# A change to a kernel

A Trainium2 kernel in raw Bass. Each change is traced through the code before it is run; then its result is given, and at the end why.

## The inputs

From the reference program:

~~~python
D_MODEL = 1024
BATCH = 1
SEQ = 512
DEPTH = 1
DEC_BATCH = 8
DEC_SEQ = 4
PAST_LEN = 256
PAGE_SIZE = 128
D_RNN = D_MODEL
RNN_BLOCKS = 16
RNN_BLOCK_W = D_RNN // RNN_BLOCKS
CONV_W = 4
LRU_C = 8.0
N_HEADS = 8
HEAD_DIM = 64
ATT_W = N_HEADS * HEAD_DIM
IDX_HEADS = 8
IDX_DIM = 64
TOPK_MAX = 256
QBLOCK = 128
N_BUCKETS = 32
MAX_DISTANCE = 128
D_FF = ((-(-8 * D_MODEL // 3) + 255) // 256) * 256
P_DIM = 256
EPS = 1e-6
IN_WIDTHS = (D_RNN, D_RNN, ATT_W, ATT_W, ATT_W, IDX_HEADS * IDX_DIM, IDX_DIM, IDX_HEADS, D_MODEL, D_MODEL)
D_IN = sum(IN_WIDTHS)
kernel_name = 'hybrid_rglru_dsa_decoder_step'
~~~

The reference program's inputs, by name, type and shape:

~~~text
x_prompt: float32 [1, 512, 1024]
x_sample: float32 [8, 4, 1024]
p_prompt: float32 [1, 1, 512, 256]
p_sample: float32 [1, 8, 4, 256]
cache_k: float32 [1, 20, 128, 8, 64]
cache_v: float32 [1, 20, 128, 8, 64]
cache_idx_k: float32 [1, 20, 128, 64]
state_rglru_h: float32 [1, 8, 1024]
state_conv: float32 [1, 8, 3, 1024]
page_table: int32 [8, 2]
rel_bias: float32 [32, 8]
norm_mix: float32 [1, 1024]
w_in: float32 [1, 1024, 6216]
conv_w: float32 [1, 4, 1024]
conv_b: float32 [1, 1024]
w_rg_a: float32 [1, 16, 64, 64]
b_rg_a: float32 [1, 1024]
w_rg_x: float32 [1, 16, 64, 64]
b_rg_x: float32 [1, 1024]
lru_lambda: float32 [1, 1024]
w_rnn_out: float32 [1, 1024, 1024]
w_att_out: float32 [1, 512, 1024]
w_o: float32 [1, 1024, 1024]
norm_ffn: float32 [1, 1024]
w_ffn_gate: float32 [1, 1024, 2816]
w_ffn_up: float32 [1, 1024, 2816]
w_ffn_down: float32 [1, 2816, 1024]
norm_ple: float32 [1, 1024]
w_ple_gate: float32 [1, 1024, 1024]
w_ple_proj: float32 [1, 256, 1024]
norm_final: float32 [1024]
~~~

## The kernel

This version passes the check below. Parts that the changes do not touch are left out, as marked.

~~~python
from contextlib import ExitStack
import numpy as np
import concourse.bass as bass
from concourse import mybir
F32 = mybir.dt.float32
F32R = mybir.dt.float32r
I32 = mybir.dt.int32
ALU = mybir.AluOpType
ACT = mybir.ActivationFunctionType
P = 128
D = 1024
DC = D // P
SEQ = 512
NB = 8
NJ = 4
NS = NB * NJ
T = SEQ + NS
HT = T // 2
TT = SEQ // P
NH = 8
HD = 64
ATT = NH * HD
HP = NH // 2
# ... lines 24 to 41 left out
RING = 4
# ... lines 43 to 51 left out
R_MIX, R_FFN, R_PLE, R_FIN, R_CW, R_CB, R_BA, R_BX, R_LAM, R_SC, R_SH = 0, 1, 2, 3, 4, 8, 9, 10, 11, 12, 36
NR = 44
C_CP, C_CS, C_HP, C_HS, NC = 0, 3, 27, 28, 36
W_AT = dict(xr=0, gr=D, q=2 * D, k=2 * D + ATT, v=2 * D + 2 * ATT, iq=2 * D + 3 * ATT,
            ik=2 * D + 4 * ATT, ga=2 * D + 4 * ATT + HD + NH, gb=3 * D + 4 * ATT + HD + NH)
def plan_tiles():
# ... lines 58 to 66 left out
    for j in range(DC):
        tiles += [w_in("ga", j), square("rnn", j, "w_rnn_out", "y")]
    for j in range(DC):
        tiles += [w_in("gb", j), square("att", j, "w_att_out", "o", HP)]
    tiles += [square("wo", j, "w_o", "m") for j in range(DC)]
    tiles += [square("pp", j, "w_ple_proj", "p", PD // P) for j in range(DC)]
    for f0, fn in FFN_HALVES:
        for f in range(f0, f0 + fn):
            tiles += [square("gate", f, "w_ffn_gate", "h"), square("up", f, "w_ffn_up", "h")]
        half = fn // 2
        for j in range(DC):
            tiles.append(("down", j, [("w_ffn_down", f0 + half * k, half, P * j, P, "f", half * k)
# ... lines 79 to 82 left out
UNITS = [(t, k, u) for t, (_, _, us) in enumerate(TILES) for k, u in enumerate(us)]
FIRST = {}
for _n, (_t, _k, _u) in enumerate(UNITS):
    FIRST.setdefault(TILES[_t][:2] if TILES[_t][0] != "down" else ("down", TILES[_t][1], UNITS[_n][2][1] >= FA), _n)
FIRST_TILE = {}
for _t, (_k, _j, _u) in enumerate(TILES):
    FIRST_TILE.setdefault(_k, _t)
NTH = {}
for _t, (_k, _j, _u) in enumerate(TILES):
# ... lines 92 to 97 stand in the diff
    jobs += ["ik"] + [("idx", s) for s in range(NH * (TT - 1))] + ["iwcol", "sidx"]
    jobs += [("kout", t) for t in range(TT + 1)]
    for b in range(NB):
        jobs += [("kts", b, 0), ("kts", b, 1)]
    jobs += [("vout", t) for t in range(TT + 1)] + [("smask", 0), ("smask", 1)]
    for c in range(DC):
# ... lines 104 to 111 stand in the diff
        jobs += [("y", t, 0), ("y", t, 1)]
    return jobs
AUX = {name: n for n, name in enumerate(plan_aux())}
def bias_onehot():
    n = np.maximum(LMAX - np.arange(LW), 0)
# ... lines 117 to 122 left out
def hybrid_decoder_step(nc, a, o):
# ... lines 124 to 126 left out
    def place(name, shape, dt=F32, over=None, plus=0):
        size = 4 * int(np.prod(shape[1:]))
        if over is None:
            spot[name] = free[0]
            free[0] += (size + 31) // 32 * 32
        else:
            spot[name] = spot[over] + plus
        assert spot[name] + size <= 229344, (name, spot[name] + size - 229344)
        return nc.alloc_sbuf_tensor_at(name, shape, dt, offset=spot[name])
    wraw = place("wraw", [P, RING, UC, P])
    whi = place("whi", [P, RING, UC, P], F32R)
    wlo = place("wlo", [P, RING, UC, P], F32R)
# ... lines 139 to 146 left out
    iqT = place("iqT", [P, HP, T])
    ikw = place("ikw", [P, T])
    ik2 = place("ik2", [P, T])
    score = [None] + [place(f"score{i}", [P, P * (i + 1)]) for i in range(1, TT)]
    score_s = place("score_s", [NS, SK + 8])
    mask0 = place("mask0", [P, P])
# ... lines 153 to 156 left out
    vtok_s = place("vtok_s", [NS, ATT])
    lru = place("lru", [P, 8, DC])
    stat = place("stat", [P, 64])
# ... lines 160 to 164 left out
    xtok = place("xtok", [P, TT + 1, D], F32, "act_hi")
# ... lines 166 to 169 left out
    prm = place("prm", [NR, D], F32, "act_lo", 17408)
    onehot = place("onehot", [NBUCK, LW], F32, "act_lo", 21504)
    relb = place("relb", [NBUCK, NH], F32, "act_lo", 24064)
    junk = place("junk", [P, D], F32, "iqT")
    diag = place("diag", [P, TT + 1, P], F32, "iqT", 4096)
# ... lines 175 to 190 left out
    bias_s = place("bias_s", [P, SK], F32, "ikw")
    bias_n = place("bias_n", [P, NJ], F32, "ikw", 1152)
    bd = place("bd", [P, DC, 2, P], F32, "iqT")
    line = 4 * (EXT + 5)
    xe = [place(f"xe{i}", [P, EXT], F32, "x", line * i) for i in range(2)]
    xc = [place(f"xc{i}", [P, EO], F32, "x", line * (2 + i)) for i in range(2)]
    rq = place("rq", [P, EO], F32, "x", line * 4)
    ig = place("ig", [P, EO], F32, "x", line * 5)
    sq = place("sq", [P, EO], F32, "x", line * 6)
# ... lines 200 to 209 stand in the diff
    p_lo = place("p_lo", [P, PD // P, T], F32R, "ikw")
    ptok = place("ptok", [P, TT + 1, PD], F32, "qT")
    pp = place("pp", [P, DC, T], F32, "qT")
    sqacc = place("sqacc", [P, T], F32, "iqT")
    sqt = [place(f"sqt{i}", [P, T], F32, "iqT", 2176 * (1 + i)) for i in range(2)]
    rb = place("rb", [P, T], F32, "iqT", 2176 * 3)
    ytok = place("ytok", [P, TT + 1, D], F32, "h_hi")
    psD = nc.alloc_psum_tensor("psD", [P, 4, 512], F32)
    psX = [nc.alloc_psum_tensor(f"psX{i}", [P, 512], F32)[:] for i in range(4)]
    lines_d = nc.dram_tensor("bias_lines", [NH, P, LW], F32, kind="Internal").ap()
    x_d = nc.dram_tensor("x_saved", [P, DC * T], F32, kind="Internal").ap()
    ctx = ExitStack()
    with ctx:
# ... lines 223 to 226 left out
        w_loaded = sems("w_loaded", RING)
        w_hi, w_lo, w_used = sem("w_hi"), sem("w_lo"), sem("w_used")
        tile_read = sems("tile_read", 2)
# ... lines 230 to 232 left out
        kpg_in, th_in, p_in, x_back = sems("kpg_in", 2), sems("th_in", 2), sem("p_in"), sem("x_back")
        ik_dup, lines_saved, x_saved = sem("ik_dup"), sem("lines_saved"), sem("x_kept")
        out_done, ktok_out = sem("out_done"), sems("ktok_out", 2)
# ... lines 236 to 242 left out
        topk_ok, mask_ok = sem("topk_ok"), sem("mask_ok")
# ... lines 244 to 247 left out
        yt_ok, y_hi, y_lo = sem("yt_ok"), sem("y_hi"), sem("y_lo")
        tm_ok, exp_ok, p_ok, tr_done = sem("tm_ok"), sem("exp_ok"), sem("p_ok"), sem("tr_done")
# ... lines 250 to 252 left out
        def tiles_of(kind):
            return [t for t, (k, _, _) in enumerate(TILES) if k == kind]
        def acc(t):
            s = 2 * (t % 2)
            return psD[:, s:s + 2, 0:HT]
        def two(ap):
            return ap.rearrange("p (a b) -> p a b", a=2)
        def seqs(ap):
            return ap.rearrange("p (b c) -> p b c", c=ST)
        def bank(job):
            return psX[AUX[job] % 2]
        def got_tile(eng, t):
            eng.wait_ge(w_used, LAST_UNIT[t] + 1)
        def got_job(eng, job):
            eng.wait_ge(aux_done, AUX[job] + 1)
        def read_job(ins, job):
            return ins.then_inc(aux_read[AUX[job] % 2], 1)
        def read_tile(ins, t):
            return ins.then_inc(tile_read[t % 2], 1)
        def job_read(eng, job):
            n = AUX[job]
            eng.wait_ge(aux_read[n % 2], n // 2 + 1)
        def tile_is_read(eng, kind, j, last=False):
            t = NTH[(kind, j, last)]
            eng.wait_ge(tile_read[t % 2], t // 2 + 1)
# ... lines 278 to 282 left out
                tile_is_read(eng, "wo", c)
# ... lines 284 to 287 left out
        U = {k: FIRST[(k, 0)] for k in ("iq", "ik", "q", "k", "v", "xr", "ga", "gb", "wo", "pp", "pg")}
# ... lines 289 to 291 left out
        def _(sp):
            def load(n):
# ... lines 294 to 296 left out
                if n >= RING:
                    sp.wait_ge(w_lo, n - RING + 1)
                src = a[w][0, P * r0:P * (r0 + rc), c0:c0 + cc].rearrange("(c p) n -> p c n", p=P)
                sp.dma_start(wraw[:, n % RING, 0:rc, 0:cc], src).then_inc(w_loaded[n % RING], 16)
# ... lines 301 to 329 left out
            sp.dma_start(x_d, x[:].rearrange("p c t -> p (c t)")).then_inc(x_saved, 16)
# ... lines 331 to 333 left out
            for n in range(RING, 8):
                load(n)
            tile_is_read(sp, "ik", 0)
            sp.dma_start(ik2[HD:P, :], ikw[0:HD, :]).then_inc(ik_dup, 16)
            load(8)
            job_read(sp, "ik")
            sp.dma_start(o["idx_k_prompt"][0, 0].rearrange("(t p) d -> p t d", p=P),
                         iktok[:, 0:TT, 0:HD]).then_inc(out_done, 16)
            sp.dma_start(o["idx_k_sample"][0].rearrange("b j d -> (b j) d"),
                         iktok[0:NS, TT, 0:HD]).then_inc(out_done, 16)
# ... lines 344 to 358 left out
            for g, w in enumerate(("w_rg_a", "w_rg_x")):
# ... lines 360 to 378 left out
            for t in range(TT + 1):
# ... lines 380 to 382 left out
                sp.dma_start(dst, vtok[:, t, :] if t < TT else vtok_s[:]).then_inc(out_done, 16)
            load(25)
            load(26)
            for b in range(2, NB):
                load(25 + b)
                sp.wait_ge(spv_b, b - 1)
# ... lines 389 to 402 stand in the diff
                src = bass.AP(tensor=lines_d.tensor, offset=LW * P * h + P - 1, ap=[[LW - 1, P], [1, SEQ]])
                sp.dma_start(th[h % 2][:], src).then_inc(th_in[h % 2], 16)
                if h >= 1:
# ... lines 406 to 411 stand in the diff
            sp.wait_ge(pv_done, STEPS)
            sp.dma_start(ptok[:, 0:TT, :], a["p_prompt"][0, 0].rearrange("(t p) d -> p t d", p=P)).then_inc(p_in, 16)
            sp.dma_start(ptok[0:NS, TT, :], a["p_sample"][0].rearrange("b j d -> (b j) d")).then_inc(p_in, 16)
            while n < U["wo"] + 4:
                load(n)
                n += 1
            sp.wait_ge(m_t, DC)
            sp.dma_start(x[:].rearrange("p c t -> p (c t)"), x_d).then_inc(x_back, 16)
            while n < len(UNITS):
                load(n)
                n += 1
            for t in range(TT + 1):
# ... lines 424 to 428 left out
                sp.dma_start(dst, ytok[0:rows, t, :]).then_inc(out_done, 16)
            sp.wait_ge(out_done, 16 * (2 + TT + 1 + 4 + TT + 1))
            sp.wait_ge(ktok_out[0], 16 * 3)
            sp.wait_ge(ktok_out[1], 16 * 2)
            sp.wait_ge(x_saved, 16)
        @block.scalar
        def _(act):
# ... lines 436 to 441 left out
            def round_weights(n):
                if n >= len(UNITS):
                    return
                _, _, (_, _, rc, _, cc, _, _) = UNITS[n]
                act.wait_ge(w_loaded[n % RING], 16 * (n // RING + 1))
                if n >= RING:
                    act.wait_ge(w_used, n - RING + 1)
                sc.copy(whi[:, n % RING, 0:rc, 0:cc], wraw[:, n % RING, 0:rc, 0:cc]).then_inc(w_hi, 1)
            def norm_hi(k, c):
                act.wait_ge(n_t, DC * k + c + 1)
                if k and c == 0:
                    act.wait_ge(w_used, h_last[k])
                sc.copy(h_hi[:, c, :], hmul[c % 2][:]).then_inc(n_hi, 1)
            def root(dst, src, signal):
                sc.activation(dst, src, ACT.Sqrt).then_inc(signal, 1)
            for t in range(TT + 1):
# ... lines 458 to 463 left out
                sc.activation(junk[0:rows, :], xtok[0:rows, t, :], ACT.Square,
                              accum_out=stat[0:rows, t:t + 1]).then_inc(sq_done, 1)
            got_job(act, "prm")
            read_job(sc.copy(prmT[:], bank("prm")[:, 0:DC * NR].rearrange("p (c r) -> p c r", r=NR)), "prm")
            got_job(act, "xs")
            read_job(sc.copy(x[:, :, SEQ:T], bank("xs")[:, 0:DC * NS].rearrange("p (c s) -> p c s", s=NS)), "xs")
# ... lines 470 to 477 left out
            sc.activation(lru[:, 1, :], lru[:, 0, :], ACT.Exp, scale=-1.0).then_inc(lru_a, 1)
# ... lines 479 to 528 left out
            for kind, dst, scale in (("q", qT, HD ** -0.5), ("k", kT, 1.0), ("v", vT, 1.0)):
                for t in tiles_of(kind):
# ... lines 531 to 535 left out
                    if kind == "v" and j == 0:
                        act.wait_ge(x_saved, 16)
# ... lines 538 to 567 left out
            def conv_line(c, t):
# ... lines 569 to 576 left out
                sc.copy(seqs(xe[s][:, S0:EXT])[:, :, 0:CW - 1],
                        prmT[:, c, R_SC:R_SH].rearrange("p (b i) -> p b i", b=NB)).then_inc(xe_ok, 1)
                sc.copy(xe[s][:, CW - 1:CW - 1 + HT], ps[:, 0, :]).then_inc(xe_ok, 1)
                sc.copy(xe[s][:, CW - 1 + HT:S0], ps[:, 1, 0:SEQ - HT]).then_inc(xe_ok, 1)
                read_tile(sc.copy(seqs(xe[s][:, S0:EXT])[:, :, CW - 1:ST],
                                  ps[:, 1, SEQ - HT:HT].rearrange("p (b j) -> p b j", j=NJ)), t)
                act.wait_ge(xe_ok, 3 * (c + 1))
                tile_is_read(act, "xr", c)
                if c >= 2:
                    act.wait_ge(u_ok, c - 1)
                sc.activation(xc[s][:], xe[s][:, 0:EO], ACT.Identity, scale=prmT[:, c, R_CW:R_CW + 1],
                              bias=prmT[:, c, R_CB:R_CB + 1]).then_inc(tap0, 1)
            def gates(c):
                if c >= 1:
                    act.wait_ge(hs_ok, c)
                for g, dst in ((0, rq), (1, ig)):
                    for k in range(2):
                        job = ("gate", c, g, k)
                        got_job(act, job)
                        read_job(sc.activation(dst[:, EH * k:EH * (k + 1)], bank(job)[:, 0:EH], ACT.Tanh, scale=0.5,
                                               bias=lru[:, 4 + g, c:c + 1]), job)
                    if g == 0:
                        job_read(act, ("gate", c, 0, 0))
                        job_read(act, ("gate", c, 0, 1))
                        sc.activation(rq[:], rq[:], ACT.Tanh, scale=lru[:, 3, c:c + 1],
                                      bias=lru[:, 3, c:c + 1]).then_inc(q_lru, 1)
            def gelu_path(c, t):
                got_tile(act, t)
                if c >= 2:
                    act.wait_ge(yt_ok, c - 1)
                elif c == 0:
                    job_read(act, ("smask", 1))
                read_tile(sc.activation(two(gel[c % 2][:]), acc(t), ACT.Gelu_apprx_tanh), t)
# ... lines 610 to 614 left out
            def y_upper(c):
                act.wait_ge(yt_ok, c + 1)
                sc.copy(act_hi[:, c, :], hmul[c % 2][:]).then_inc(y_hi, 1)
            act.wait_ge(lru_v, 1)
            for c in range(DC):
# ... lines 620 to 622 left out
                conv_line(c, FIRST_TILE["xr"] + 2 * c)
# ... lines 624 to 627 left out
                round_weights(n + RING)
                if c >= 1:
                    y_upper(c - 1)
                gelu_path(c, FIRST_TILE["gr"] + 2 * c)
                round_weights(n + 1 + RING)
                n += 2
# ... lines 634 to 646 stand in the diff
                act.wait_ge(tr_done, s + 1)
                if s >= 2:
                    act.wait_ge(pv_done, s - 1)
                elif s == 0:
                    act.wait_ge(y_lo, DC)
                sc.copy(pT[s % 2][:, 0:s % TT + 1, :].rearrange("p k t -> p (k t)"), psX[2][:, 0:w])\
                    .then_inc(pT_ok, 1)
# ... lines 654 to 667 stand in the diff
                    tile_is_read(act, *(("rnn", k - 2) if k < DC + 2 else ("att", k - 2 - DC)))
                elif k == 0:
# ... lines 670 to 688 stand in the diff
                    upper(act_hi[:, j - 1, :], j - 1, m_hi, 0.5)
                if j >= 1 and j - 1 <= TT:
                    t = j - 1
                    c0, c1 = (P * t, P * (t + 1)) if t < TT else (SEQ, T)
                    got_job(act, ("p", t))
                    sc.copy(p_hi[:, :, c0:c1], bank(("p", t))[:, 0:2 * (c1 - c0)].rearrange("p (k t) -> p k t", k=2))\
# ... lines 695 to 704 left out
            for j in range(DC):
                round_weights(n + RING)
# ... lines 707 to 710 left out
            for j in range(DC):
                t = FIRST_TILE["pp"] + j
                norm_hi(1, j)
                got_tile(act, t)
                read_tile(sc.copy(two(pp[:, j, :]), acc(t)), t)
                round_weights(n + RING)
                n += 1
            k = 0
            for half, (f0, fn) in enumerate(FFN_HALVES):
                t0 = FIRST_TILE["gate"] + half * (2 * FA + DC)
                for f in range(fn):
                    t = t0 + 2 * f
                    got_tile(act, t)
                    if k >= 2:
                        tile_is_read(act, "up", k - 2)
                    read_tile(sc.activation(two(sg[k % 2][:]), acc(t), ACT.Silu), t)
                    round_weights(n + RING)
                    round_weights(n + 1 + RING)
                    n += 2
                    if f >= 1:
                        tile_is_read(act, "up", k - 1)
                        upper(act_hi[:, f - 1, :], k - 1, f_hi)
                    k += 1
                tile_is_read(act, "up", k - 1)
                upper(act_hi[:, fn - 1, :], k - 1, f_hi)
                for j in range(DC):
                    round_weights(n + RING)
                    round_weights(n + 1 + RING)
# ... lines 739 to 770 left out
        def _(dve):
# ... lines 772 to 780 left out
            def norm_scale(k, c, gain, factor):
# ... lines 782 to 788 left out
                v.scalar_tensor_tensor(hmul[c % 2][:], x[:, c, :], prmT[:, c, gain:gain + 1], factor,
                                       ALU.mult, ALU.mult).then_inc(n_t, 1)
# ... lines 791 to 804 left out
            inverse_mean(stat[:, 8:8 + TT + 1], stat[:, 0:TT + 1]).then_inc(rstd_v, 2)
# ... lines 806 to 846 left out
            v.tensor_scalar(lru[:, 5, :], prmT[:, :, R_BX], 0.5, None, ALU.mult).then_inc(lru_v, 1)
# ... lines 848 to 857 left out
            for st in range(NH * (TT - 1)):
# ... lines 859 to 864 left out
                else:
                    dve.wait_ge(idx_acc, st)
# ... lines 867 to 900 left out
            for i in range(1, TT):
                top_k(score[i], P * (i + 1), TOPK_P, P)
                to_mask(score[i][:]).then_inc(topk_ok, 1)
# ... lines 904 to 931 left out
            def conv_taps(c):
                s = c % 2
                dve.wait_ge(tap0, c + 1)
                for j in range(1, CW):
                    link(v.scalar_tensor_tensor(xc[s][:], xe[s][:, j:j + EO], prmT[:, c, R_CW + j:R_CW + j + 1],
                                                xc[s][:], ALU.mult, ALU.add))
                v.tensor_copy(stO[:, c, C_CP:C_CS], xe[s][:, SEQ:S0])
                v.tensor_copy(stO[:, c, C_CS:C_HP].rearrange("p (b i) -> p b i", b=NB),
                              seqs(xe[s][:, S0:EXT])[:, :, NJ:ST]).then_inc(xc_ok, 1)
            def recurrence(c):
                s = c % 2
                dve.wait_ge(q_lru, c + 1)
                if c:
                    dve.wait_ge(yt_ok, c)
                link(v.tensor_scalar(hs[:], rq[:], 1.0, None, ALU.add))
                link(v.reciprocal(hs[:], hs[:]))
                dve.wait_ge(sqrt_ok, c + 1)
                link(v.tensor_tensor(sq[:], sq[:], hs[:], ALU.mult))
                v.tensor_scalar(rq[:], hs[:], 2.0, -1.0, ALU.mult, ALU.add)
                job_read(dve, ("gate", c, 1, 0))
                job_read(dve, ("gate", c, 1, 1))
                link(v.scalar_tensor_tensor(ig[:], ig[:], 1.0, xc[s][:], ALU.add, ALU.mult))
                link(v.tensor_tensor(ig[:], ig[:], sq[:], ALU.mult))
# ... lines 955 to 960 left out
                v.tensor_tensor_scan(hs[:], rq[:], ig[:], 0.0, ALU.mult, ALU.add).then_inc(hs_ok, 1)
                dve.wait_ge(hs_ok, c + 1)
                v.tensor_copy(stO[:, c, C_HP:C_HS], hs[:, SEQ - 1:SEQ])
                v.tensor_copy(stO[:, c, C_HS:NC].rearrange("p (b i) -> p b i", i=1), seqs(hs[:, SEQ:EO])[:, :, ST - 1:ST])
                tile_is_read(dve, "gr", c)
# ... lines 966 to 968 left out
                link(v.tensor_tensor(hmul[s][:, 0:SEQ], hs[:, 0:SEQ], gel[s][:, 0:SEQ], ALU.mult))
                v.tensor_tensor(hmul[s][:, SEQ:T].rearrange("p (b j) -> p b j", j=NJ),
                                seqs(hs[:, SEQ:EO])[:, :, CW - 1:ST],
                                gel[s][:, SEQ:T].rearrange("p (b j) -> p b j", j=NJ), ALU.mult).then_inc(yt_ok, 1)
# ... lines 973 to 986 left out
                    sample_out_lo()
            y_lower(DC - 1)
            def logits(st):
                i = st % TT
# ... lines 991 to 1028 stand in the diff
            def merged_lower(k):
                dve.wait_ge(m_hi, k + 1)
                v.scalar_tensor_tensor(act_lo[:, k, :], hmul[k % 2][:], 0.5, act_hi[:, k, :].bitcast(F32),
                                       ALU.mult, ALU.subtract).then_inc(m_lo, 1)
            for j in range(DC):
                t = FIRST_TILE["att"] + 2 * j
                got_tile(dve, t)
                tile_is_read(dve, "gb", j)
                if j == 0:
                    dve.wait_ge(pv_done, STEPS)
# ... lines 1039 to 1041 left out
                read_tile(v.scalar_tensor_tensor(two(hmul[j % 2][:]), two(sg[j % 2][:]), 1.0, acc(t),
                                                 ALU.add, ALU.mult), t)
                tile_is_read(dve, "att", j)
                tile_is_read(dve, "rnn", j)
                v.tensor_tensor(hmul[j % 2][:], hmul[j % 2][:], x[:, j, :], ALU.add).then_inc(m_t, 1)
                if j >= 1:
                    merged_lower(j - 1)
                if j >= 1 and j - 1 <= TT:
# ... lines 1050 to 1052 left out
                    read_job(v.tensor_tensor(p_lo[:, :, c0:c1],
                                             bank(("p", tt))[:, 0:2 * (c1 - c0)].rearrange("p (k t) -> p k t", k=2),
                                             p_hi[:, :, c0:c1].bitcast(F32), ALU.subtract), ("p", tt))
            merged_lower(DC - 1)
            def add_square(k, c):
# ... lines 1058 to 1061 left out
                else:
                    dve.wait_ge(sqacc_ok, i)
                    ins = v.tensor_tensor(sqacc[:], sqacc[:], sqt[i % 2][:], ALU.add)
                ins.then_inc(sqacc_ok, 1)
            def row_factor(jobs):
                for k, job in enumerate(jobs):
                    got_job(dve, job)
                    half = rb[:, HT * k:HT * (k + 1)]
                    read_job(v.tensor_scalar(half, bank(job)[:, 0:HT], 1.0 / D, EPS, ALU.mult, ALU.add), job)
# ... lines 1071 to 1073 left out
            for j in range(DC):
                t = FIRST_TILE["wo"] + j
                got_tile(dve, t)
                read_tile(v.tensor_tensor(two(x[:, j, :]), two(x[:, j, :]), acc(t), ALU.add), t)
# ... lines 1078 to 1088 left out
                    tile_is_read(dve, "gate", k)
# ... lines 1090 to 1132 left out
            inverse_mean(stat[:, 40:40 + TT + 1], stat[:, 40:40 + TT + 1]).then_inc(fs_v, 1)
# ... lines 1134 to 1141 left out
        def _(pool):
            g_ = nc.gpsimd
# ... lines 1144 to 1148 left out
            def lower_weights(n):
# ... lines 1150 to 1154 left out
                g_.tensor_tensor(wlo[:, s, 0:rc, 0:cc], wraw[:, s, 0:rc, 0:cc], whi[:, s, 0:rc, 0:cc].bitcast(F32),
                                 ALU.subtract).then_inc(w_lo, 1)
            def norm_lo(k, c):
                pool.wait_ge(n_hi, DC * k + c + 1)
                g_.tensor_tensor(h_lo[:, c, :], hmul[c % 2][:], h_hi[:, c, :].bitcast(F32), ALU.subtract)\
                    .then_inc(n_lo_p, 1)
            def causal(ap, fill):
                return g_.affine_select(out=ap, in_=ap, compare_op=ALU.is_ge, fill=fill, base=0,
                                        pattern=[[-1, P]], channel_multiplier=1)
            def own_new_keys(ap, fill):
                v = ap.rearrange("p (b j) -> p b j", j=NJ)
                link(g_.affine_select(out=v, in_=v, compare_op=ALU.is_ge, fill=fill, base=0,
                                      pattern=[[-NJ, NB], [-1, NJ]], channel_multiplier=1))
                return g_.affine_select(out=v, in_=v, compare_op=ALU.is_ge, fill=fill, base=NJ - 1,
                                        pattern=[[NJ, NB], [0, NJ]], channel_multiplier=-1)
            link(g_.memset(ident[:], 0.0))
            g_.affine_select(out=ident[:], in_=ident[:], compare_op=ALU.not_equal, fill=1.0, base=0,
                             pattern=[[-1, P]], channel_multiplier=1).then_inc(ident_ok, 1)
            g_.memset(stat[:], 1.0).then_inc(pool_const, 1)
            g_.memset(iwtok[:], 0.0).then_inc(ident_ok, 1)
            link(g_.memset(mask0[:], 0.0))
            link(causal(mask0[:], OFF))
            for c in range(DC):
                if c < RING:
# ... lines 1179 to 1183 left out
            link(g_.memset(sel[:], 0.0))
            v = sel[:].rearrange("p g (b h j) -> p (g b) h j", b=NB // 2, h=NH)
            link(g_.affine_select(out=v, in_=v, compare_op=ALU.not_equal, fill=1.0, base=0,
                                  pattern=[[-NJ, NB], [0, NH], [-1, NJ]], channel_multiplier=1))
            link(g_.memset(hm[:], 1.0))
            link(g_.affine_select(out=hm[:], in_=hm[:], compare_op=ALU.is_ge, fill=0.0, base=0,
                                  pattern=[[-NS, NB // 2], [-NJ, NH]], channel_multiplier=1))
            g_.affine_select(out=hm[:], in_=hm[:], compare_op=ALU.is_ge, fill=0.0, base=NJ - 1,
                             pattern=[[NS, NB // 2], [NJ, NH]], channel_multiplier=-1).then_inc(pool_const, 1)
            for n in range(len(UNITS)):
                if n == U["iq"] + HP - 1:
                    all_read(pool, "iq", HP)
                    pool.wait_ge(n_t, DC)
                    link(g_.memset(iqbd[:], 0.0))
                    for h in range(2):
                        rows = slice(HD * h, HD * (h + 1))
                        dst = iqbd[rows].rearrange("p b (m h j) -> p b m h j", h=2, j=NJ)[:, :, :, h, :]
                        src = iqT[rows, :, SEQ:T].rearrange("p m (b j) -> p b m j", j=NJ)
                        for m in range(HP):
                            g_.tensor_copy(dst[:, :, m, :], src[:, :, m, :]).then_inc(iqbd_ok, 1)
                        pool.wait_ge(iqbd_ok, HP * (h + 1))
                if n == U["xr"]:
                    job_read(pool, ("vout", TT))
                    for s in range(2):
                        ins = g_.memset(xe[s][:, 0:CW - 1], 0.0)
                        if s:
                            ins.then_inc(bd_zero, 1)
                        else:
# ... lines 1212 to 1217 stand in the diff
                        pool.wait_ge(idx_acc, NH * i)
                        causal(score[i][:, P * i:P * (i + 1)], MASKED).then_inc(masked_in, 1)
                    pool.wait_ge(ss_copied, 1)
                    job_read(pool, "sidx")
                    own_new_keys(score_s[:, PAST:SK], MASKED).then_inc(masked_in, 1)
                    pool.wait_ge(masked_in, TT)
                if n == U["q"] + HP + 1:
# ... lines 1225 to 1227 left out
                    link(g_.memset(qbd[:], 0.0))
                    for h in range(2):
                        rows = slice(HD * h, HD * (h + 1))
                        for m in range(HP):
                            c0 = NJ * (2 * m + h)
                            g_.tensor_copy(qbd[rows, :, m, c0:c0 + NJ],
# ... lines 1234 to 1236 left out
                    g_.memset(bd[:], 0.0).then_inc(bd_zero, 1)
                if n == U["k"] + HP - 1:
                    pool.wait_ge(topk_ok, 1)
                    own_new_keys(score_s[:, PAST:SK], OFF).then_inc(mask_ok, 1)
                    pool.wait_ge(mask_ok, 1)
                if n == U["ga"] - 3:
# ... lines 1243 to 1260 stand in the diff
        @block.tensor
        def _(pe):
            te = nc.tensor
            def start_job(job):
                n = AUX[job]
                if n >= 2:
                    pe.wait_ge(aux_read[n % 2], n // 2)
                return bank(job)
            def end_job(ins):
                return ins.then_inc(aux_done, 1)
            def turn(out, src):
                rows = src.shape[0]
                return te.transpose(out, src, ident[0:rows, 0:rows])
            operands = {"h": (h_hi, h_lo), "y": (act_hi, act_lo), "m": (act_hi, act_lo), "f": (act_hi, act_lo),
                        "p": (p_hi, p_lo)}
            def wait_operand(n, c):
                kind = TILES[UNITS[n][0]][0]
                firsts = (0, FIRST[("gate", 0)], U["pg"])
# ... lines 1279 to 1284 left out
                elif n == U["ga"] + 1:
                    pe.wait_ge(y_lo, c + 1)
                elif n == U["gb"] + 1:
                    pe.wait_ge(o_lo, c + 1)
                    pe.wait_ge(so_lo, 2 * HP)
                elif n == U["wo"]:
                    pe.wait_ge(m_lo, c + 1)
                elif n == U["pp"]:
                    job_read(pe, ("p", TT - 1))
                    job_read(pe, ("p", TT))
                elif n in (FIRST[("down", 0, False)], FIRST[("down", 0, False)] + 1):
# ... lines 1296 to 1314 stand in the diff
                            ins = te.matmul(psD[0:cc, b0 + half, 0:HT], w[:, s, c, 0:cc],
# ... lines 1316 to 1322 stand in the diff
                    for t in range(TT):
                        pe.wait_ge(x_in[t], 16)
                for t in range(TT):
                    ins = turn(x_bank[:, P * t:P * (t + 1)], xtok[:, t, P * c:P * (c + 1)])
                end_job(ins)
# ... lines 1328 to 1330 left out
            for c in range(DC):
                ins = turn(b[:, NR * c:NR * (c + 1)], prm[:, P * c:P * (c + 1)])
# ... lines 1333 to 1335 left out
            for c in range(DC):
                ins = turn(b[:, NS * c:NS * (c + 1)], xtok[0:NS, TT, P * c:P * (c + 1)])
# ... lines 1338 to 1350 left out
            run(0)
            pe.wait_ge(idxp_in, 16 * 2 * NB * NPG)
            for n in range(4):
                b = start_job(("iks", n))
                for k in range(4):
                    ins = turn(b[:, P * k:P * (k + 1)], idxp[:, 4 * n + k].rearrange("p r d -> p (r d)"))
# ... lines 1357 to 1359 left out
            for k, job in enumerate(("lines_a", "lines_b")):
# ... lines 1361 to 1364 left out
            for g in range(2):
                ins = turn(b[:, NS * g:NS * (g + 1)], sel[:, g, :])
            end_job(ins)
            for n in range(1, U["q"]):
                run(n)
            b = start_job("ik")
            tile_is_read(pe, "ik", 0)
            kw = HD + NH
            for t in range(TT + 1):
                c0, c1 = (P * t, P * (t + 1)) if t < TT else (SEQ, T)
                ins = turn(b[0:c1 - c0, kw * t:kw * (t + 1)], ikw[0:kw, c0:c1])
# ... lines 1376 to 1455 left out
            def gate_sums(c):
                for g in range(2):
                    for k in range(2):
                        b = start_job(("gate", c, g, k))
# ... lines 1460 to 1465 left out
            def past_values(q):
                pe.wait_ge(kpg_in[q % 2], 16 * NPG * (NB // 2 + q // 2 + 1))
                g, r = q // 4, q % 4
                for m in range(HP):
                    out = psX[2][:, 64 * m + 8 * q:64 * m + 8 * q + 8]
# ... lines 1471 to 1474 left out
                    ins = te.matmul(out, vtok_s[:, P * m:P * (m + 1)], ptn[:, g, c0:c0 + 8], start=False, stop=True)
                ins.then_inc(spv_b, 1)
            for n in range(U["xr"] + 1, U["ga"]):
                run(n)
                k = n - U["xr"]
                if k == 1:
                    pe.wait_ge(mask_ok, 1)
# ... lines 1482 to 1486 left out
                if k == 2:
                    b = start_job("spt")
                    pe.wait_ge(sp_ok, 2)
                    for kk in range(NPG):
                        for g in range(2):
                            ins = turn(b[:, P * (2 * kk + g):P * (2 * kk + g + 1)], ps_s[:, g, PG * kk:PG * (kk + 1)])
                    end_job(ins)
                    b = start_job("spn")
                    for g in range(2):
                        ins = turn(b[0:NS, P * g:P * (g + 1)], ps_s[:, g, PAST:SK])
# ... lines 1497 to 1503 left out
            def attend_products(s):
                h, i = s // TT, s % TT
                w = P * (i + 1)
                b = start_job(("qk", s))
                end_job(te.matmul(b[:, 0:w], qT[head_rows(h), h // 2, P * i:w], kT[head_rows(h), h // 2, 0:w],
                                  start=True, stop=True))
            def attend_turn(s):
                i = s % TT
                pe.wait_ge(p_ok, s + 1)
                if s == 0:
                    pe.wait_ge(so_lo, 2 * HP)
# ... lines 1515 to 1521 stand in the diff
                pe.wait_ge(pT_ok, s + 1)
                if s == 0:
                    job_read(pe, ("smask", 1))
                elif s % (2 * TT) == 0:
                    pe.wait_ge(o_lo, s // (2 * TT))
                for k in range(i + 1):
                    ins = te.matmul(psX[3][head_rows(h), P * i:P * (i + 1)], vtok[:, k, HD * h:HD * (h + 1)],
# ... lines 1529 to 1553 stand in the diff
                    t = k // 2 - 1
                    c0, c1 = (P * t, P * (t + 1)) if t < TT else (SEQ, T)
                    w = c1 - c0
                    b = start_job(("p", t))
                    pe.wait_ge(p_in, 32)
                    for kk in range(2):
                        ins = turn(b[:, w * kk:w * (kk + 1)], ptok[0:w, t, P * kk:P * (kk + 1)])
                    end_job(ins)
            def sum_squares(k, jobs):
                pe.wait_ge(sqacc_ok, DC * (k + 1))
                for half, job in enumerate(jobs):
                    b = start_job(job)
                    end_job(te.matmul(b[:, 0:HT], ones[:], sqacc[:, HT * half:HT * (half + 1)], start=True, stop=True))
            for n in range(U["wo"], U["pp"]):
                run(n)
            sum_squares(0, ("ss1a", "ss1b"))
            for n in range(U["pp"], U["pg"]):
                run(n)
            sum_squares(1, ("ss2a", "ss2b"))
            for n in range(U["pg"], len(UNITS)):
                run(n)
# ... lines 1575 to 1581 left out
            for t in range(TT + 1):
                c0, c1 = (P * t, P * (t + 1)) if t < TT else (SEQ, T)
                for half in range(2):
                    b = start_job(("y", t, half))
                    for c in range(4):
                        ins = turn(b[0:c1 - c0, P * c:P * (c + 1)], pp[:, 4 * half + c, c0:c1])
# ... lines 1588 to 1592 left out
_OUTS = [("y_prompt", (1, SEQ, D)), ("y_sample", (NB, NJ, D)), ("k_prompt", (1, 1, SEQ, NH, HD)),
         ("v_prompt", (1, 1, SEQ, NH, HD)), ("idx_k_prompt", (1, 1, SEQ, HD)), ("h_prompt", (1, 1, D)),
         ("conv_prompt", (1, 1, CW - 1, D)), ("k_sample", (1, NB, NJ, NH, HD)), ("v_sample", (1, NB, NJ, NH, HD)),
         ("idx_k_sample", (1, NB, NJ, HD)), ("h_sample", (1, NB, D)), ("conv_sample", (1, NB, CW - 1, D))]
# ... lines 1597 to 1602 left out
    arrays, ins, outs = {}, {}, {}
# ... lines 1604 to 1607 left out
        ins[name] = nc.dram_tensor(f"in_{name}", array.shape, _mybir.dt.from_np(array.dtype),
                                   kind="ExternalInput").ap()
# ... lines 1610 to 1614 left out
~~~

## The check

Each version is built for the chip and then run in the instruction-level simulator with its race detector on. The run must end, and the outputs must be finite and agree with the reference within bounds. A version can fail by a data race, a semaphore race, a deadlock, NaN or inf, wrong values, a read of memory that it has not written, or a refusal by the build. The simulator fills memory that was never written with NaN and refuses most reads of bytes that still belong to an earlier tile.

## Change 1, to the kernel above

~~~diff
--- before.py
+++ after.py
@@ -92,6 +92,7 @@
     NTH[(_k, _j, _k == "down" and _u[0][1] >= FA)] = _t
 LAST_UNIT = {t: n for n, (t, _, _) in enumerate(UNITS)}
 STEPS = NH * TT
+OROW_CHUNK = 5
 def plan_aux():
     jobs = ["prm", "xs"] + [("x", c) for c in range(4)] + ["rstd_a", "rstd_b"] + [("x", c) for c in range(4, DC)]
     jobs += [("iks", n) for n in range(4)] + ["lines_a", "lines_b", "selT"]
@@ -104,8 +105,10 @@
         jobs += [("gate", c, 0, 0), ("gate", c, 0, 1), ("gate", c, 1, 0), ("gate", c, 1, 1)]
         if c == 0:
             jobs += ["spt", "spn"]
-    jobs += ["st_a", "st_b"]
-    jobs += [("qk", s) for s in range(STEPS)]
+    for s in range(STEPS):
+        jobs.append(("qk", s))
+        if s == 3:
+            jobs += ["st_a", "st_b"]
     jobs += [("p", t) for t in range(TT + 1)]
     jobs += ["ss1a", "ss1b", "ss2a", "ss2b", "ss3"]
     for t in range(TT + 1):
@@ -200,10 +203,10 @@
     stO = place("stO", [P, DC, NC], F32, "x", line * 7)
     hs = place("hs", [P, EO], F32, "tail")
     gel = [place(f"gel{i}", [P, T], F32, "tail" if i else "ikw", 2304 if i else 2176) for i in range(2)]
-    orow = place("orow", [NC, D], F32, "iqT", 0)
+    orow = place("orow", [NC, D], F32, "x", 4 * T * OROW_CHUNK)
     th = [place(f"th{i}", [P, SEQ], F32, "iqT", 2048 * i) for i in range(2)]
     tm = [place(f"tm{i}", [P, SEQ], F32, "iqT", 4096 + 2048 * i) for i in range(2)]
-    pr = [place(f"pr{i}", [P, SEQ], F32, "ikw", 2048 * i) for i in range(2)]
+    pr = [place(f"pr{i}", [P, SEQ], F32, "vtok_s" if i == 2 else "ikw", 2048 * i % 4096) for i in range(3)]
     pT = [place(f"pT{i}", [P, TT, P], F32, "hmul0", 2048 * i) for i in range(2)]
     sg = [place(f"sg{i}", [P, T], F32, "tail", 2176 * i) for i in range(2)]
     p_hi = place("p_hi", [P, PD // P, T], F32R, "vtok")
@@ -389,14 +392,8 @@
                 pages(kpg[b % 2], "cache_v", b, kpg_in[b % 2])
             for n in range(33, 39):
                 load(n)
-            job_read(sp, "st_a")
-            job_read(sp, "st_b")
-            sp.dma_start(o["conv_prompt"][0, 0], orow[C_CP:C_CS, :]).then_inc(out_done, 16)
-            sp.dma_start(o["conv_sample"][0].rearrange("b i d -> (b i) d"), orow[C_CS:C_HP, :]).then_inc(out_done, 16)
-            sp.dma_start(o["h_prompt"][0], orow[C_HP:C_HS, :]).then_inc(out_done, 16)
-            sp.dma_start(o["h_sample"][0], orow[C_HS:NC, :]).then_inc(out_done, 16)
-            sp.wait_ge(out_done, 16 * (2 + TT + 1 + 4))
             n = 39
+            job_read(sp, ("gate", DC - 1, 1, 1))
             for h in range(NH):
                 if h >= 2:
                     sp.wait_ge(tm_ok, TT * (h - 1))
@@ -406,6 +403,14 @@
                     load(n)
                     load(n + 1)
                     n += 2
+                if h == 1:
+                    job_read(sp, "st_a")
+                    job_read(sp, "st_b")
+                    sp.dma_start(o["conv_prompt"][0, 0], orow[C_CP:C_CS, :]).then_inc(out_done, 16)
+                    sp.dma_start(o["conv_sample"][0].rearrange("b i d -> (b i) d"), orow[C_CS:C_HP, :])\
+                        .then_inc(out_done, 16)
+                    sp.dma_start(o["h_prompt"][0], orow[C_HP:C_HS, :]).then_inc(out_done, 16)
+                    sp.dma_start(o["h_sample"][0], orow[C_HS:NC, :]).then_inc(out_done, 16)
             while n < U["gb"] + 4:
                 load(n)
                 n += 1
@@ -634,13 +639,10 @@
                 gates(c)
                 lru_root(c)
             y_upper(DC - 1)
-            for k, job in enumerate(("st_a", "st_b")):
-                got_job(act, job)
-                read_job(sc.copy(orow[:, SEQ * k:SEQ * (k + 1)], bank(job)[0:NC, :]), job)
             def attend_exp(s):
                 w = P * (s % TT + 1)
                 job_read(act, ("qk", s))
-                sc.activation(pr[s % 2][:, 0:w], pr[s % 2][:, 0:w], ACT.Exp, bias=stat[:, 24 + s % 2:25 + s % 2],
+                sc.activation(pr[s % 3][:, 0:w], pr[s % 3][:, 0:w], ACT.Exp, bias=stat[:, 24 + s % 2:25 + s % 2],
                               scale=-1.0, accum_out=stat[:, 26 + s % 2:27 + s % 2]).then_inc(exp_ok, 1)
             def attend_turned(s):
                 w = P * (s % TT + 1)
@@ -654,14 +656,13 @@
             def attend_out_hi(m):
                 act.wait_ge(pv_done, 2 * TT * (m + 1))
                 sc.copy(act_hi[:, 8 + m, 0:SEQ], psX[3][:]).then_inc(o_hi, 1)
-            def attend(i):
-                for s in (2 * i, 2 * i + 1):
-                    if s < STEPS:
-                        attend_exp(s)
-                    if 1 <= s <= STEPS:
-                        attend_turned(s - 1)
-                    if s >= 9 and (s - 9) % 8 == 0:
-                        attend_out_hi((s - 9) // 8)
+            def attend(s):
+                if 2 <= s < STEPS + 2:
+                    attend_turned(s - 2)
+                if s < STEPS:
+                    attend_exp(s)
+                if s >= 10 and (s - 10) % 8 == 0:
+                    attend_out_hi((s - 10) // 8)
             def gate_tanh(k, t):
                 got_tile(act, t)
                 if k >= 2:
@@ -670,19 +671,28 @@
                     act.wait_ge(hs_ok, DC)
                     act.wait_ge(yt_ok, DC)
                 read_tile(sc.activation(two(sg[k % 2][:]), acc(t), ACT.Tanh, scale=0.5), t)
-            for j in range(DC):
-                gate_tanh(j, FIRST_TILE["ga"] + 2 * j)
+            def state_rows():
+                for k, job in enumerate(("st_a", "st_b")):
+                    got_job(act, job)
+                    read_job(sc.copy(orow[:, SEQ * k:SEQ * (k + 1)], bank(job)[0:NC, :]), job)
+            for i in range(2 * DC):
+                attend(2 * i)
+                if i % 2 == 0:
+                    gate_tanh(i // 2, FIRST_TILE["ga"] + i)
                 round_weights(n + RING)
-                attend(2 * j)
-                round_weights(n + 1 + RING)
-                attend(2 * j + 1)
-                n += 2
-            attend(2 * DC)
+                n += 1
+                attend(2 * i + 1)
+                if i == 1:
+                    state_rows()
+            attend(STEPS)
             def upper(dst, k, hi_ok, scale=1.0):
                 sc.activation(dst, hmul[k % 2][:], ACT.Copy, scale=scale).then_inc(hi_ok, 1)
             for j in range(DC):
                 gate_tanh(DC + j, FIRST_TILE["gb"] + 2 * j)
                 round_weights(n + RING)
+                if j == 0:
+                    attend(STEPS + 1)
+                    attend(STEPS + 2)
                 round_weights(n + 1 + RING)
                 if j >= 1:
                     act.wait_ge(m_t, j)
@@ -991,38 +1001,44 @@
                 w = P * (i + 1)
                 got_job(dve, ("qk", st))
                 dve.wait_ge(tm_ok, st + 1)
-                if st >= 2:
-                    dve.wait_ge(tr_done, st - 1)
-                read_job(v.tensor_tensor_reduce(pr[st % 2][:, 0:w], bank(("qk", st))[:, 0:w], tm[st % 2][:, 0:w],
+                if st >= 3:
+                    dve.wait_ge(tr_done, st - 2)
+                read_job(v.tensor_tensor_reduce(pr[st % 3][:, 0:w], bank(("qk", st))[:, 0:w], tm[st % 2][:, 0:w],
                                                 -1.0, 3.0e38, ALU.add, ALU.min, stat[:, 24 + st % 2:25 + st % 2]),
                          ("qk", st))
             def normal(st):
                 w = P * (st % TT + 1)
                 dve.wait_ge(exp_ok, st + 1)
                 link(v.reciprocal(stat[:, 28 + st % 2:29 + st % 2], stat[:, 26 + st % 2:27 + st % 2]))
-                v.tensor_scalar(pr[st % 2][:, 0:w], pr[st % 2][:, 0:w], stat[:, 28 + st % 2:29 + st % 2], None,
+                v.tensor_scalar(pr[st % 3][:, 0:w], pr[st % 3][:, 0:w], stat[:, 28 + st % 2:29 + st % 2], None,
                                 ALU.mult).then_inc(p_ok, 1)
             def attend_out_lo(m):
                 dve.wait_ge(o_hi, m + 1)
                 v.tensor_tensor(act_lo[:, 8 + m, 0:SEQ], psX[3][:], act_hi[:, 8 + m, 0:SEQ].bitcast(F32),
                                 ALU.subtract).then_inc(o_lo, 1)
-            def attend(i):
-                for st in (2 * i, 2 * i + 1):
-                    if st < STEPS:
-                        logits(st)
-                        normal(st)
-                    if st >= 9 and (st - 9) % 8 == 0:
-                        attend_out_lo((st - 9) // 8)
-            for j in range(DC):
-                attend(2 * j)
-                t = FIRST_TILE["rnn"] + 2 * j
-                got_tile(dve, t)
-                tile_is_read(dve, "ga", j)
-                if j == 0:
-                    dve.wait_ge(x_saved, 16)
-                read_tile(v.scalar_tensor_tensor(two(x[:, j, :]), two(sg[j % 2][:]), 1.0, acc(t), ALU.add, ALU.mult), t)
-                attend(2 * j + 1)
-            attend(2 * DC)
+            def attend(st):
+                if st < STEPS:
+                    logits(st)
+                if 1 <= st <= STEPS:
+                    normal(st - 1)
+                if st >= 10 and (st - 10) % 8 == 0:
+                    attend_out_lo((st - 10) // 8)
+            for i in range(2 * DC):
+                attend(2 * i)
+                if i % 2:
+                    j = i // 2
+                    t = FIRST_TILE["rnn"] + 2 * j
+                    got_tile(dve, t)
+                    tile_is_read(dve, "ga", j)
+                    if j == 0:
+                        dve.wait_ge(x_saved, 16)
+                    if j == OROW_CHUNK:
+                        dve.wait_ge(out_done, 16 * (2 + TT + 1 + 4))
+                    read_tile(v.scalar_tensor_tensor(two(x[:, j, :]), two(sg[j % 2][:]), 1.0, acc(t),
+                                                     ALU.add, ALU.mult), t)
+                attend(2 * i + 1)
+            for st in range(STEPS, STEPS + 3):
+                attend(st)
             def lower(dst, k, hi, hi_ok, lo_ok):
                 dve.wait_ge(hi_ok, k + 1)
                 v.tensor_tensor(dst, hmul[k % 2][:], hi.bitcast(F32), ALU.subtract).then_inc(lo_ok, 1)
@@ -1212,6 +1228,18 @@
                             link(ins)
                 if n - U["pp"] in range(1, DC, 2):
                     norm_lo(1, n - U["pp"])
+                if U["ga"] <= n < U["gb"]:
+                    for s in (2 * (n - U["ga"]), 2 * (n - U["ga"]) + 1):
+                        h, i = s // TT, s % TT
+                        w = P * (i + 1)
+                        if i == 0:
+                            pool.wait_ge(th_in[h % 2], 16 * (h // 2 + 1))
+                        if s == 0:
+                            pool.wait_ge(mask_ok, TT)
+                        if s >= 2:
+                            job_read(pool, ("qk", s - 2))
+                        m = mask0 if i == 0 else score[i]
+                        g_.tensor_tensor(tm[s % 2][:, 0:w], th[h % 2][:, SEQ - w:SEQ], m[:], ALU.add).then_inc(tm_ok, 1)
                 lower_weights(n + RING)
                 if n == U["q"] + HP:
                     for i in range(1, TT):
@@ -1243,18 +1271,6 @@
                     for i in range(1, TT):
                         pool.wait_ge(topk_ok, 1 + i)
                         causal(score[i][:, P * i:P * (i + 1)], OFF).then_inc(mask_ok, 1)
-                if U["ga"] <= n < U["gb"]:
-                    for s in (2 * (n - U["ga"]), 2 * (n - U["ga"]) + 1):
-                        h, i = s // TT, s % TT
-                        w = P * (i + 1)
-                        if i == 0:
-                            pool.wait_ge(th_in[h % 2], 16 * (h // 2 + 1))
-                        if s == 0:
-                            pool.wait_ge(mask_ok, TT)
-                        if s >= 2:
-                            job_read(pool, ("qk", s - 2))
-                        m = mask0 if i == 0 else score[i]
-                        g_.tensor_tensor(tm[s % 2][:, 0:w], th[h % 2][:, SEQ - w:SEQ], m[:], ALU.add).then_inc(tm_ok, 1)
                 if n == U["pg"] - 1:
                     for c in range(1, DC, 2):
                         norm_lo(2, c)
@@ -1296,19 +1312,20 @@
                     pe.wait_ge(f_lo, c + 1)
                 elif n in (FIRST[("down", 0, True)], FIRST[("down", 0, True)] + 1):
                     pe.wait_ge(f_lo, FA + c + 1)
-            def run(n):
+            def run(n, first=True, last=True):
                 t, part, (_, _, rc, _, cc, operand, k0) = UNITS[n]
                 parts = len(TILES[t][2])
                 s = n % RING
-                if part == 0 and t >= 2:
-                    pe.wait_ge(tile_read[t % 2], t // 2)
-                pe.wait_ge(w_lo, n + 1)
+                if first:
+                    if part == 0 and t >= 2:
+                        pe.wait_ge(tile_read[t % 2], t // 2)
+                    pe.wait_ge(w_lo, n + 1)
                 b0 = 2 * (t % 2)
                 if operand == "o":
                     hi, lo = act_hi[:, 8:FA, :], act_lo[:, 8:FA, :]
                 else:
                     hi, lo = operands[operand][0][:], operands[operand][1][:]
-                for c in range(rc):
+                for c in range(0 if first else rc // 2, rc if last else rc // 2):
                     wait_operand(n, k0 + c)
                     for w, m in ((whi, hi), (whi, lo), (wlo, hi)):
                         for half in range(2):
@@ -1316,7 +1333,12 @@
                                             m[:, k0 + c, HT * half:HT * (half + 1)],
                                             start=(part == 0 and c == 0 and w is whi and m is hi),
                                             stop=(part == parts - 1 and c == rc - 1 and w is wlo))
-                ins.then_inc(w_used, 1)
+                if last:
+                    ins.then_inc(w_used, 1)
+            def run_around(n, work):
+                run(n, last=False)
+                work()
+                run(n, first=False)
             def x_chunk(c):
                 x_bank = start_job(("x", c))
                 if c == 0:
@@ -1515,7 +1537,7 @@
                 else:
                     pe.wait_ge(pT_ok, s)
                 for k in range(i + 1):
-                    ins = turn(psX[2][:, P * k:P * (k + 1)], pr[s % 2][:, P * k:P * (k + 1)])
+                    ins = turn(psX[2][:, P * k:P * (k + 1)], pr[s % 3][:, P * k:P * (k + 1)])
                 ins.then_inc(tr_done, 1)
             def attend_values(s):
                 h, i = s // TT, s % TT
@@ -1529,25 +1551,27 @@
                                     pT[s % 2][:, k, :], start=(k == 0), stop=(k == i),
                                     tile_position=(0, HD * (h % 2)))
                 ins.then_inc(pv_done, 1)
+            def attend(s):
+                if s < STEPS:
+                    attend_products(s)
+                if 2 <= s < STEPS + 2:
+                    attend_turn(s - 2)
+                if 3 <= s:
+                    attend_values(s - 3)
             for n in range(U["ga"], U["gb"]):
-                run(n)
-                if n == U["ga"]:
-                    pe.wait_ge(yt_ok, DC)
+                s = 2 * (n - U["ga"])
+                run_around(n, lambda: attend(s))
+                attend(s + 1)
+                if n == U["ga"] + 1:
                     for k, job in enumerate(("st_a", "st_b")):
                         b = start_job(job)
                         for c in range(4):
                             ins = turn(b[0:NC, P * c:P * (c + 1)], stO[:, 4 * k + c, :])
                         end_job(ins)
-                last = n == U["gb"] - 1
-                s0 = 2 * (n - U["ga"])
-                for s in range(s0, s0 + (4 if last else 2)):
-                    if s < STEPS:
-                        attend_products(s)
-                    if 1 <= s <= STEPS:
-                        attend_turn(s - 1)
-                    if 2 <= s <= STEPS + 1:
-                        attend_values(s - 2)
-            for n in range(U["gb"], U["wo"]):
+            run_around(U["gb"], lambda: attend(STEPS))
+            attend(STEPS + 1)
+            attend(STEPS + 2)
+            for n in range(U["gb"] + 1, U["wo"]):
                 run(n)
                 k = n - U["gb"]
                 if k >= 2 and k % 2 == 0 and k // 2 - 1 <= TT:
~~~

### Trace

1. Hunks in order.
- `OROW_CHUNK = 5`: new constant.
- `plan_aux`: `st_a`, `st_b` move behind `("qk", 3)`; AUX numbers shift.
- `orow` moves from `iqT` to `x` plus `4*T*5`; `pr` gains a third buffer over `vtok_s`.
- SP: the four state stores move to `h == 1`; the `out_done` wait becomes `job_read(("gate", 7, 1, 1))`.
- ACT: `orow` copies move into `state_rows`; `pr[s % 3]`; `attend_turned` lags by 2.
- DVE: `normal` lags by 1; `tr_done` wait becomes `st - 2`; `out_done` wait at `j == 5`.
- Pool: the `tm` block moves ahead of `lower_weights`.
- PE: `run` splits in halves; turn lags 2, values lag 3; `pe.wait_ge(yt_ok, DC)` is removed; the `stO` transposes move to `U["ga"] + 1`.

2. AUX parity. Let A be the index of `("qk", 0)`. Then qk0..3 are A..A+3, `st_a` A+4, `st_b` A+5, qk4 A+6. Two jobs are inserted, so qk s keeps parity A+s. PE issues qk2, qk3 in unit ga+1, then the st jobs, then qk4: plan order holds.

3. Is `stO` complete without the `yt_ok` wait? Writers are DVE copies in `conv_taps` and `recurrence`, the last two issued before the op carrying `yt_ok`. Unit ga+1 runs `pe.wait_ge(y_lo, c + 1)` up to c = 7 before the transposes, and `y_lower(DC - 1)` follows `recurrence(7)` on DVE. The Trainium skill, "PSUM — Partial Sum Buffer", states the VectorE queue is strict FIFO. The body of `y_lower` is left out; `y_upper` waits `yt_ok >= c + 1`. This is at least as late as the removed wait.

4. `orow` bytes. T = 544, so chunk 5 starts at 10880; `orow` takes 4096, ending at 14976, which enters chunk 6 (13056 to 15232). EXT = 3+512+8·7 = 571 from the `seqs` slices, `line` = 2304. So `orow` overlaps `rq` (9216–11520), `ig` (11520–13824) and `sq` (from 13824). `stO` starts at 16128, clear. ACT writes `orow` after `y_upper(7)`, which waited `yt_ok >= 8`, after the recurrence reads. DVE writes `x[:, 5]` after `out_done >= 176`, and chunk 6 follows on the same queue. 176 = 16·(2+5+4), and the later `ytok` stores come far after, so the count is unambiguous.

5. Does `x[:, j]` overwrite `stO` or `xe` early? `stO` spans 16128–17280, chunk 7 (15232–17408), written at j = 7 after the 176 wait, which follows the st jobs. `x[:, 0]` covers `xe[0]`, read by DVE earlier and by ACT before `tap0`. Closed.

6. `th` over `iqT`. `bd` (8192 bytes of `iqT`) is read by gate matmuls. `job_read(sp, ("gate", 7, 1, 1))` follows the last gate job, and matmuls finish in program order by the Trainium skill, "TensorE: Matmul & The Clock Gate". `tm` at 4096 also lies over `bd`; Pool at s = 0 waits `th_in[0]`, which follows that SP wait. Closed by that chain.

7. `pr[2]` over `vtok_s`. Offset 4096 % 4096 = 0, 2048 bytes, exactly `vtok_s`'s 512 floats. First write: `logits(2)`, after `got_job(qk2)`. PE's `past_values` reads precede qk2 on PE. The `v_sample` store reads it too; the old `sp.wait_ge(out_done, ...)` that ordered it is gone. Is the DMA's completion known to DVE at `logits(2)`? Pool's `job_read(pool, ("vout", TT))` covers only the copy into `vtok_s`. SP issues the store, later issues `th`; the Trainium skill, "DMA: Bandwidth & Descriptors", states HWDGE completion is not FIFO per issuing engine. The printed `out_done` waits are DVE's at j = 5 (i = 11, after `logits(2)` at i = 1) and SP's final one. Lines 344–358, 380–382 and 973–986 are left out. On the printed lines, no wait on `out_done` orders the store's read of `vtok_s` before the write of `pr[2]`.

8. Related removal: `vtok` is read by the same stores and overlaid by `p_hi`, written by ACT in the gb loop after `m_t >= j`, which follows DVE's 176 wait. Closed. `vT` and `iktok` placements are left out.

9. `stat` slots. `logits(s)` writes `stat[24 + s%2]`, read as bias by `attend_exp(s)`. DVE order: L0, L1, N0, L2, N1. L2 follows N0, which waited `exp_ok >= 1`, so exp0 has read slot 24. Slot 26: exp(s) writes it, N(s-2) reads it. ACT order puts `attend_turned(s-2)` before exp(s); it waits `tr_done >= s-1`, and turn(s-2) waited `p_ok >= s-1`. Closed for s = 2..31. Slot 28: N(s) rewrites after N(s-2) on one queue, with the waited `link` of N(s-1) between.

10. `pr` reuse. L3 writes `pr[0]`, waits `tr_done >= 1`, turn(0) done. L31 writes `pr[1]`, waits 29, turn(28), 28 % 3 = 1. Correct.

11. `psX[3]`. values(8) waits `o_lo >= 1`; it is issued in PE attend(11). `attend_out_hi(0)` at ACT attend(10) needs `pv_done >= 8`, values(7), issued in PE attend(10), needing pT(7) from ACT attend(9). `attend_out_lo(0)` sits in DVE attend(10), after N9, which needs exp9. No cycle. The last, m = 3, needs values(31) in PE attend(34), needing ACT attend(33), which comes after `gate_tanh(8)`; the gb tile finishes before PE attend(33). Runs.

12. Cycle test around the split units. Unit ga+1 second half needs `y_lo`, done before DVE attends. qk2 needs L0 read; turn(0) needs N0, after L1, needing qk1 (issued) and tm1. `st_a` needs L2, `st_b` L3; L3 is in attend(3), after DVE's rnn0 op at i = 1, which needs unit ga+1 complete and `gate_tanh(0)`. PE completes it before attend(3); L3's `tr_done >= 1` came in attend(2). qk4 needs `state_rows`, at ACT i = 1 after exp3. Fine. SP at h = 1 blocks on st reads after loading 39, 40; `U` values are left out, and whether ga+1's weights are loaded by then cannot be settled. Pool: tm(2), at n = ga+1, needs L0 only; tm(s) for the current unit needs L(s-2), issued a unit earlier, and `lower_weights` runs RING ahead. tm(2k+1) needs L(2k-1), behind no later PE work.

13. `job_read(pool, ("qk", 4))` counts A+6's increment from DVE; `st_a`'s from ACT precedes it through `start_job`. Each count has one order.

14. Weighing. Indices, slots and wait cycles close on the printed lines. The open item is step 7: the `v_sample` store reading `vtok_s` against `logits(2)` writing `pr[2]`, with the only early `out_done` wait removed. An unseen wait could close it, and the weight-load order of step 12 stays unsettled. The forecast is a data race at the first write of `pr[2]`.

Verdict before the run: it fails with a data race (chance of passing: 35 in 100).

### Result

The version deadlocked.

~~~text
DeadlockException: Deadlock detected!
simulate(): machine quiescent with 34 timeline(s) still parked — deadlock:
  core 0 I-1065: parked on SemWait { wait: SyncWait { sync_type: semaphore, id: 188, ant_name: Some("pv_done"), wait_mode: sem_ge_imm, wait_value: Some(32), wait_reg: None }, receive_overhead_ns: 0 }
  core 0 I-2151: parked on SemWait { wait: SyncWait { sync_type: semaphore, id: 101, ant_name: Some("w_loaded1"), wait_mode: sem_ge_imm, wait_value: Some(224), wait_reg: None }, receive_overhead_ns: 4 }
  core 0 I-3898: parked on SemWait { wait: SyncWait { sync_type: semaphore, id: 189, ant_name: Some("o_hi"), wait_mode: sem_ge_imm, wait_value: Some(4), wait_reg: None }, receive_overhead_ns: 7 }
  core 0 I-4697: parked on SemWait { wait: SyncWait { sync_type: semaphore, id: 104, ant_name: Some("w_hi"), wait_mode: sem_ge_imm, wait_value: Some(54), wait_reg: None }, receive_overhead_ns: 35 }
[cut]
~~~

## Trying a fix

The message, cut after four waits, shows SP at `pv_done` 32, ACT at `w_loaded1` 224, DVE at `o_hi` 4 and Pool at `w_hi` 54. 224 is 16·14, so ACT is in `round_weights(53)`, unit `U["gb"] + 4`. SP loads that unit only behind `sp.wait_ge(pv_done, STEPS)`. `values(31)` needs `pT_ok` 32 from ACT's `attend(STEPS + 1)`, which the change put behind this same `round_weights(n + RING)`: a cycle. Both remaining ACT attends must precede that rounding. An earlier load would also serve; moving the calls leaves the ring schedule alone. Apart from the deadlock, on the printed lines no early `out_done` wait comes before `pr[2]` is written. `logits(2)` is now made to wait for the first seven `out_done` stores.

~~~diff
--- before.py
+++ after.py
@@ -690,8 +690,8 @@
             for j in range(DC):
                 gate_tanh(DC + j, FIRST_TILE["gb"] + 2 * j)
-                round_weights(n + RING)
                 if j == 0:
                     attend(STEPS + 1)
                     attend(STEPS + 2)
+                round_weights(n + RING)
                 round_weights(n + 1 + RING)
                 if j >= 1:
@@ -1004,4 +1004,6 @@
                 if st >= 3:
                     dve.wait_ge(tr_done, st - 2)
+                elif st == 2:
+                    dve.wait_ge(out_done, 16 * (2 + TT + 1))
                 read_job(v.tensor_tensor_reduce(pr[st % 3][:, 0:w], bank(("qk", st))[:, 0:w], tm[st % 2][:, 0:w],
                                                 -1.0, 3.0e38, ALU.add, ALU.min, stat[:, 24 + st % 2:25 + st % 2]),
~~~

ACT now copies `pT` for step 31 and finishes `o_hi` 4 with weights already loaded, so `pv_done` reaches 32 and SP loads unit 53. The tile that `gate_tanh(8)` awaits completes before PE's `attend(33)`. The new count is 112; the four state stores follow `state_rows`, which follows `logits(3)`, so their increments are ordered after the wait. The remaining risk is a race over reused bytes in left-out lines, or one past the old stall. Chance of passing: 83 in 100.

The patched version passed the check.

The run confirms that the cycle is gone; the patched version was not run on a chip. The first hunk cures it and gives up rounding unit 53 ahead of ACT's last attends. "Both remaining ACT attends must precede that rounding" is too strong: only `attend(STEPS + 1)` feeds `values(31)`. "Finishes `o_hi` 4" does not come before `pv_done` 32 either: `attend_out_hi(3)` itself waits for `pv_done` 32, and the `pT` copy for step 31 alone lets `values(31)` run. The `out_done` hunk was not tested alone, so its need is unproven.

## Why change 1 failed

The rule comes from the code: a wait that only work queued behind it on the same engine can satisfy, directly or through other engines, never passes. The SP lines also stand in the passing kernel, where ACT's `attend(2 * DC)` issued the last `pT` copy before the gb loop and so before the first rounding that needed a later load. The waits are explicit and cyclic on every schedule, so a chip would hang too (not run).

The trace in hindsight. Step 11 went wrong: "needing ACT attend(33), which comes after `gate_tanh(8)`; the gb tile finishes before PE attend(33). Runs." It took `gate_tanh(8)` for the only blocker, but the diff prints `round_weights(n + RING)` between it and `attend(STEPS + 1)`.

Step 12 tested SP's loads only at `h == 1` and stopped at "`U` values are left out". The bound in `while n < U["gb"] + 4` is enough to show the cycle, given that the `h` loop ends before that unit. Step 14's claim that wait cycles close was false.

The race of steps 7 and 14, `vtok_s` against `pr[2]`, was not reported. The failing run had passed `logits(2)` when it stalled, for DVE was parked in its last `attend_out_lo`. A wait in the lines left out may order the two. The patched version adds a wait there, so its pass does not tell whether the race was real.

To carry over. When pipeline tail work is moved later on an engine, list every blocking call now ahead of it, such as a wait on a weight load, and check that the queue issuing that load is not itself parked on the tail's final semaphore count.
